# Layout of the split query operand for the attention score matmuls, and the on-chip space that holds it

A Trainium2 kernel in Tile, reviewed for correctness before it was run.

## The reference

~~~python
import math
import jax, jax.numpy as jnp
from jax import lax
import numpy as np
D_MODEL = 1024
BATCH = 1
SEQ = 2048
DEPTH = 1
SSD_INNER = 1024
SSD_HEADS = 16
SSD_HEAD_DIM = 64
SSD_GROUPS = 2
SSD_STATE = 128
SSD_CONV = 4
SSD_CHUNK = 128
SSD_CONV_DIM = SSD_INNER + 2 * SSD_GROUPS * SSD_STATE
CONF_WIDTH = 512
CONF_KERNEL = 31
ATTN_HEADS = 8
ATTN_KV_HEADS = 2
ATTN_HEAD_DIM = 64
ATTN_WIDTH = ATTN_HEADS * ATTN_HEAD_DIM
ATTN_KV_WIDTH = ATTN_KV_HEADS * ATTN_HEAD_DIM
WINDOW = 128
ATTN_BLOCK = 128
N_BUCKETS = 32
MAX_DISTANCE = 128
PLE_DIM = 256
MIX_WIDTH = SSD_INNER + CONF_WIDTH + ATTN_WIDTH
EPS = 1e-6
SPLIT_SIZES = (
    SSD_INNER,
    SSD_CONV_DIM,
    SSD_HEADS,
    2 * CONF_WIDTH,
    CONF_WIDTH,
    ATTN_WIDTH,
    ATTN_KV_WIDTH,
    ATTN_KV_WIDTH,
    ATTN_WIDTH,
)
IN_WIDTH = sum(SPLIT_SIZES)
kernel_name = "hybrid_ssd_conformer_swa_parallel_block"
def rms_norm(x, w):
    xf = x.astype(jnp.float32)
    y = xf * lax.rsqrt(jnp.mean(xf * xf, axis=-1, keepdims=True) + EPS)
    return (y * w.astype(jnp.float32)).astype(x.dtype)
def layer_norm(x, w, b):
    xf = x.astype(jnp.float32)
    mu = jnp.mean(xf, axis=-1, keepdims=True)
    xc = xf - mu
    y = xc * lax.rsqrt(jnp.mean(xc * xc, axis=-1, keepdims=True) + EPS)
    return (y * w.astype(jnp.float32) + b.astype(jnp.float32)).astype(x.dtype)
def causal_depthwise_conv(u, w, b):
    k, c = w.shape
    out = lax.conv_general_dilated(
        u, w[:, None, :].astype(u.dtype), window_strides=(1,), padding=[(k - 1, 0)],
        dimension_numbers=('NWC', 'WIO', 'NWC'), feature_group_count=c)
    return out + b.astype(u.dtype)
def split_columns(u):
    parts, start = [], 0
    for size in SPLIT_SIZES:
        parts.append(u[..., start:start + size])
        start += size
    return parts
def ssd_mixer(z, xbc, dt_raw, conv_w, conv_b, dt_bias, a_log, d_skip, norm_w):
    bsz, seq, _ = xbc.shape
    nc = seq // SSD_CHUNK
    hpg = SSD_HEADS // SSD_GROUPS
    xbc = jax.nn.silu(causal_depthwise_conv(xbc, conv_w, conv_b))
    xs = xbc[..., :SSD_INNER]
    bm = xbc[..., SSD_INNER:SSD_INNER + SSD_GROUPS * SSD_STATE]
    cm = xbc[..., SSD_INNER + SSD_GROUPS * SSD_STATE:]
    x = xs.reshape(bsz, nc, SSD_CHUNK, SSD_GROUPS, hpg, SSD_HEAD_DIM)
    bm = bm.reshape(bsz, nc, SSD_CHUNK, SSD_GROUPS, SSD_STATE)
    cm = cm.reshape(bsz, nc, SSD_CHUNK, SSD_GROUPS, SSD_STATE)
    dt = jax.nn.softplus(dt_raw.astype(jnp.float32) + dt_bias.astype(jnp.float32))
    a = -jnp.exp(a_log.astype(jnp.float32))
    dt = dt.reshape(bsz, nc, SSD_CHUNK, SSD_GROUPS, hpg)
    da = dt * a.reshape(SSD_GROUPS, hpg)
    a_cs = jnp.cumsum(jnp.transpose(da, (0, 1, 3, 4, 2)), axis=-1)
    xdt = x * dt[..., None]
    seg = a_cs[..., :, None] - a_cs[..., None, :]
    causal = jnp.tril(jnp.ones((SSD_CHUNK, SSD_CHUNK), dtype=bool))
    lmat = jnp.exp(jnp.where(causal, seg, -jnp.inf))
    cb = jnp.einsum('bclgn,bcsgn->bcgls', cm, bm)
    y_diag = jnp.einsum('bcgls,bcgrls,bcsgrp->bclgrp', cb, lmat, xdt)
    decay_states = jnp.exp(a_cs[..., -1:] - a_cs)
    states = jnp.einsum('bclgn,bcgrl,bclgrp->bcgrpn', bm, decay_states, xdt)
    a_tot = a_cs[..., -1]
    def step(h, inp):
        st, dec = inp
        return h * jnp.exp(dec)[..., None, None] + st, h
    h0 = jnp.zeros((bsz, SSD_GROUPS, hpg, SSD_HEAD_DIM, SSD_STATE), states.dtype)
    _, h_in = lax.scan(step, h0, (jnp.moveaxis(states, 1, 0), jnp.moveaxis(a_tot, 1, 0)))
    h_in = jnp.moveaxis(h_in, 0, 1)
    y_off = jnp.einsum('bclgn,bcgrpn,bcgrl->bclgrp', cm, h_in, jnp.exp(a_cs))
    y = y_diag + y_off + x * d_skip.reshape(SSD_GROUPS, hpg)[:, :, None]
    y = y.reshape(bsz, seq, SSD_INNER)
    yg = (y * jax.nn.silu(z.astype(y.dtype))).reshape(bsz, seq, SSD_GROUPS, SSD_INNER // SSD_GROUPS)
    yg = yg.astype(jnp.float32)
    yg = yg * lax.rsqrt(jnp.mean(yg * yg, axis=-1, keepdims=True) + EPS)
    return yg.reshape(bsz, seq, SSD_INNER) * norm_w.astype(jnp.float32)
def conformer_conv(u, dw_w, dw_b, ln_w, ln_b):
    glu = u[..., :CONF_WIDTH] * jax.nn.sigmoid(u[..., CONF_WIDTH:])
    h = causal_depthwise_conv(glu, dw_w, dw_b)
    return jax.nn.silu(layer_norm(h, ln_w, ln_b))
def t5_bucket(dist):
    max_exact = N_BUCKETS // 2
    d = jnp.maximum(dist, 0)
    large = max_exact + (jnp.log(jnp.maximum(d, 1).astype(jnp.float32) / max_exact)
                         / math.log(MAX_DISTANCE / max_exact) * (N_BUCKETS - max_exact)).astype(jnp.int32)
    large = jnp.minimum(large, N_BUCKETS - 1)
    return jnp.where(d < max_exact, d, large)
def sliding_window_attention(q, k, v, sinks, rel_bias):
    bsz, seq, _ = q.shape
    nb = seq // ATTN_BLOCK
    grp = ATTN_HEADS // ATTN_KV_HEADS
    q = q.reshape(bsz, nb, ATTN_BLOCK, ATTN_KV_HEADS, grp, ATTN_HEAD_DIM)
    k = k.reshape(bsz, seq, ATTN_KV_HEADS, ATTN_HEAD_DIM)
    v = v.reshape(bsz, seq, ATTN_KV_HEADS, ATTN_HEAD_DIM)
    pad = ((0, 0), (ATTN_BLOCK, 0), (0, 0), (0, 0))
    def band(t):
        prev = jnp.pad(t, pad)[:, :seq].reshape(bsz, nb, ATTN_BLOCK, ATTN_KV_HEADS, ATTN_HEAD_DIM)
        cur = t.reshape(bsz, nb, ATTN_BLOCK, ATTN_KV_HEADS, ATTN_HEAD_DIM)
        return jnp.concatenate([prev, cur], axis=2)
    kb, vb = band(k), band(v)
    s = jnp.einsum('bnqkgd,bnskd->bnkgqs', q, kb).astype(jnp.float32) * (ATTN_HEAD_DIM ** -0.5)
    q_idx = jnp.arange(ATTN_BLOCK)[:, None]
    s_idx = jnp.arange(2 * ATTN_BLOCK)[None, :]
    dist = q_idx + ATTN_BLOCK - s_idx
    bias = rel_bias.astype(jnp.float32)[t5_bucket(dist)]
    bias = jnp.transpose(bias, (2, 0, 1)).reshape(ATTN_KV_HEADS, grp, ATTN_BLOCK, 2 * ATTN_BLOCK)
    blk = jnp.arange(nb)[:, None, None]
    valid = (dist >= 0) & (dist < WINDOW) & ((blk > 0) | (s_idx >= ATTN_BLOCK))
    s = jnp.where(valid[None, :, None, None], s + bias, -jnp.inf)
    sink = sinks.astype(jnp.float32).reshape(1, 1, ATTN_KV_HEADS, grp, 1, 1)
    m = jnp.maximum(jnp.max(s, axis=-1, keepdims=True), sink)
    e = jnp.exp(s - m)
    probs = e / (jnp.sum(e, axis=-1, keepdims=True) + jnp.exp(sink - m))
    o = jnp.einsum('bnkgqs,bnskd->bnqkgd', probs.astype(vb.dtype), vb)
    return o.reshape(bsz, seq, ATTN_WIDTH)
def hybrid_layer(x, p_i, pre_norm_w, w_in, ssd_conv_w, ssd_conv_b, ssd_dt_bias, ssd_a_log, ssd_d,
                 ssd_norm_w, conf_dw_w, conf_dw_b, conf_ln_w, conf_ln_b, attn_sinks, rel_bias,
                 w_out, post_norm_w, ple_proj, ple_gate):
    hn = rms_norm(x, pre_norm_w)
    u = jnp.einsum('bld,de->ble', hn, w_in)
    z, xbc, dt_raw, conf_in, conf_gate, q, k, v, attn_gate = split_columns(u)
    y_ssd = ssd_mixer(z, xbc, dt_raw, ssd_conv_w, ssd_conv_b, ssd_dt_bias, ssd_a_log, ssd_d, ssd_norm_w)
    y_conf = conformer_conv(conf_in, conf_dw_w, conf_dw_b, conf_ln_w, conf_ln_b) * jax.nn.silu(conf_gate)
    y_attn = sliding_window_attention(q, k, v, attn_sinks, rel_bias) * jax.nn.silu(attn_gate)
    y = jnp.concatenate([y_ssd.astype(x.dtype), y_conf.astype(x.dtype), y_attn.astype(x.dtype)], axis=-1)
    h = x + rms_norm(jnp.einsum('ble,ed->bld', y, w_out), post_norm_w)
    gate = jax.nn.sigmoid(jnp.einsum('bld,de->ble', h, ple_gate))
    return h + jnp.einsum('blp,pd->bld', p_i, ple_proj) * gate
def setup_inputs(seed: int = 0) -> dict:
    key = jax.random.key(seed)
    ks = jax.random.split(key, 24)
    f32 = jnp.float32
    nrm = lambda k, shape, scale: jax.random.normal(k, shape, f32) * scale
    dt = jnp.exp(jax.random.uniform(ks[6], (DEPTH, SSD_HEADS), f32) * (math.log(0.1) - math.log(0.001)) + math.log(0.001))
    dt_bias = dt + jnp.log(-jnp.expm1(-dt))
    return {
        "x": nrm(ks[0], (BATCH, SEQ, D_MODEL), 1.0),
        "p": nrm(ks[1], (DEPTH, BATCH, SEQ, PLE_DIM), 1.0),
        "pre_norm_w": 1.0 + nrm(ks[2], (DEPTH, D_MODEL), 0.05),
        "w_in": nrm(ks[3], (DEPTH, D_MODEL, IN_WIDTH), D_MODEL ** -0.5),
        "ssd_conv_w": nrm(ks[4], (DEPTH, SSD_CONV, SSD_CONV_DIM), SSD_CONV ** -0.5),
        "ssd_conv_b": nrm(ks[5], (DEPTH, SSD_CONV_DIM), 0.02),
        "ssd_dt_bias": dt_bias,
        "ssd_a_log": jnp.log(jax.random.uniform(ks[7], (DEPTH, SSD_HEADS), f32, 1.0, 16.0)),
        "ssd_d": 1.0 + nrm(ks[8], (DEPTH, SSD_HEADS), 0.1),
        "ssd_norm_w": 1.0 + nrm(ks[9], (DEPTH, SSD_INNER), 0.05),
        "conf_dw_w": nrm(ks[10], (DEPTH, CONF_KERNEL, CONF_WIDTH), CONF_KERNEL ** -0.5),
        "conf_dw_b": nrm(ks[11], (DEPTH, CONF_WIDTH), 0.02),
        "conf_ln_w": 1.0 + nrm(ks[12], (DEPTH, CONF_WIDTH), 0.05),
        "conf_ln_b": nrm(ks[13], (DEPTH, CONF_WIDTH), 0.02),
        "attn_sinks": nrm(ks[14], (DEPTH, ATTN_HEADS), 0.5),
        "rel_bias": nrm(ks[15], (N_BUCKETS, ATTN_HEADS), 0.1),
        "w_out": nrm(ks[16], (DEPTH, MIX_WIDTH, D_MODEL), MIX_WIDTH ** -0.5),
        "post_norm_w": 1.0 + nrm(ks[17], (DEPTH, D_MODEL), 0.05),
        "ple_proj": nrm(ks[18], (DEPTH, PLE_DIM, D_MODEL), PLE_DIM ** -0.5),
        "ple_gate": nrm(ks[19], (DEPTH, D_MODEL, D_MODEL), D_MODEL ** -0.5),
    }
def reference(x, p, pre_norm_w, w_in, ssd_conv_w, ssd_conv_b, ssd_dt_bias, ssd_a_log, ssd_d,
              ssd_norm_w, conf_dw_w, conf_dw_b, conf_ln_w, conf_ln_b, attn_sinks, rel_bias,
              w_out, post_norm_w, ple_proj, ple_gate):
    h = x
    for i in range(DEPTH):
        h = hybrid_layer(h, p[i], pre_norm_w[i], w_in[i], ssd_conv_w[i], ssd_conv_b[i], ssd_dt_bias[i],
                         ssd_a_log[i], ssd_d[i], ssd_norm_w[i], conf_dw_w[i], conf_dw_b[i], conf_ln_w[i],
                         conf_ln_b[i], attn_sinks[i], rel_bias, w_out[i], post_norm_w[i], ple_proj[i],
                         ple_gate[i]).astype(x.dtype)
    return h
_drawn_inputs = setup_inputs
def setup_inputs(seed=0):
    import zlib
    import numpy as np
    out = dict(_drawn_inputs(seed))
    spreads = {}
    factors = {'ssd_conv_b': 2.913,
     'conf_dw_b': 8.0,
     'conf_ln_w': 5.961,
     'conf_ln_b': 28.598,
     'attn_sinks': 47.797,
     'rel_bias': 30.373,
     'ssd_d': 2.991,
     'ssd_norm_w': 3.397}
    for name, (base, spread) in spreads.items():
        noise = np.random.default_rng([zlib.crc32(name.encode()), seed]).standard_normal(out[name].shape)
        drawn = base * np.exp(spread * noise) if base else spread * noise
        out[name] = __import__('jax').numpy.asarray(drawn.astype(out[name].dtype))
    for name, factor in factors.items():
        out[name] = (out[name] * factor).astype(out[name].dtype)
    return out
~~~

## The kernel before

This version passed the check below.

Parts that the change does not touch are left out, as marked.

~~~python
import math
from contextlib import ExitStack
import concourse.bass as bass
import concourse.tile as tile
from concourse import mybir
from concourse._compat import with_exitstack
F32 = mybir.dt.float32
F32R = mybir.dt.float32r
I32 = mybir.dt.int32
AF = mybir.ActivationFunctionType
ALU = mybir.AluOpType
P = 128
T = 2048
D = 1024
KD = D // P
TC = 512
NCHUNK = T // TC
NB = TC // P
EPS = 1e-6
NEG = -1e30
TILES = (
    ["dt", "k", "v", "B0", "C0", "B1", "C1"]
# ... lines 23 to 30 left out
TIDX = {n: i for i, n in enumerate(TILES)}
# ... lines 32 to 50 left out
NPAR = _n
# ... lines 52 to 67 left out
):
    nc = tc.nc
    V, A, G, PE = nc.vector, nc.scalar, nc.gpsimd, nc.tensor
    const = ctx.enter_context(tc.tile_pool(name="const", bufs=1))
    dram = ctx.enter_context(tc.tile_pool(name="dram", bufs=1, space=bass.MemoryType.DRAM))
    wp = ctx.enter_context(tc.tile_pool(name="wp", bufs=1))
    psum = ctx.enter_context(tc.tile_pool(name="psum", bufs=1, space=bass.MemoryType.PSUM))
    PSB = {"pp": 5, "m": 2, "y": 1}
    def ps(tag):
        return psum.tile([P, TC], F32, tag=tag, name=f"ps_{tag}", bufs=PSB[tag])
    act = ctx.enter_context(tc.tile_pool(name="act", bufs=8))
    wk = ctx.enter_context(tc.tile_pool(name="wk", bufs=1))
    def t512(name, dtype=F32):
        return wk.tile([P, TC], dtype, tag="t", name=name, bufs=10)
    def t1024(name):
        return wk.tile([P, 2 * TC], F32, tag="t4", name=name, bufs=4)
    def pair(t):
        return t.rearrange("p (k t) -> p k t", k=2)
    def act_tiles():
        return act.tile([P, 2, TC], F32R, tag="ah", name="ah"), act.tile([P, 2, TC], F32R, tag="al", name="al")
    y_d = dram.tile([16, P, T], F32, name="y_d")
    cg_d = dram.tile([4, P, T], F32, name="cg_d")
    acs_d = dram.tile([16, T], F32, name="acs_d")
    bias_d = dram.tile([8, P, 384], F32, name="bias_d")
    h_d = dram.tile([8, P, T], F32, name="h_d")
    cst_sb = const.tile([P, 2 * P], F32, name="cst_sb")
# ... lines 94 to 96 left out
    par_sb = const.tile([P, NPAR], F32, name="par_sb")
# ... lines 98 to 101 left out
    ones = const.tile([P, P], F32, name="ones")
# ... lines 103 to 111 left out
    def rsqrt_cols(dst, src, mul, add):
        n = src.shape[1]
        v = wk.tile([P, n], F32, tag="rs_v", name="rs_v", bufs=2)
        V.tensor_scalar(out=v, in0=src, scalar1=mul, scalar2=add, op0=ALU.mult, op1=ALU.add)
        gi = wk.tile([P, n], I32, tag="rs_i", name="rs_i", bufs=2)
        V.tensor_scalar(out=gi, in0=v.bitcast(I32), scalar1=1, scalar2=None, op0=ALU.arith_shift_right)
        g = wk.tile([P, n], F32, tag="rs_g", name="rs_g", bufs=2)
        V.tensor_scalar(out=g.bitcast(I32), in0=gi, scalar1=-1.0, scalar2=float(0x5F3759DF), op0=ALU.mult, op1=ALU.add)
        t = wk.tile([P, n], F32, tag="rs_t", name="rs_t", bufs=2)
# ... lines 121 to 131 left out
    def cols(n=1):
        return wk.tile([P, n * NB], F32, tag="cols", name="cols", bufs=4)
# ... lines 134 to 137 left out
    def make_row(r):
# ... lines 139 to 141 left out
        rt = wk.tile([n, P], F32, tag="rt", name="rt", bufs=2)
        A.copy(rt, pt[0:n, 0:P])
        row = dram.tile([n // NB, TC], F32, tag=f"row{n}", name="row", bufs=12 if n == NB else NCHUNK)
        nc.scalar.dma_start(out=row.rearrange("i (b t) -> (i b) t", t=P), in_=rt)
        return [row[i, :] for i in range(n // NB)]
    def load_row(row, rb_=None):
# ... lines 148 to 150 left out
        return rb_
    def split(hi, lo, src):
        A.copy(hi, src)
        V.tensor_tensor(out=lo, in0=src, in1=hi.bitcast(F32), op=ALU.subtract)
    def load_w(src, nk=KD):
        st = wp.tile([P, KD, P], F32, tag="wst", name="wst", bufs=2)
        nc.sync.dma_start(out=st[:, 0:nk, :], in_=src)
        hi = wp.tile([P, KD, P], F32R, tag="whi", name="whi", bufs=5)
        lo = wp.tile([P, KD, P], F32R, tag="wlo", name="wlo", bufs=5)
        split(hi[:, 0:nk, :], lo[:, 0:nk, :], st[:, 0:nk, :])
        return hi, lo
    def mm3(out, w, acts, nk, start=True, stop=True):
        hi, lo = w
        for k in range(nk):
# ... lines 165 to 167 left out
            PE.matmul(out, lhsT=hi[:, k, :], rhs=ah, start=False, stop=stop and k == nk - 1)
    pending = []
    def advance():
        for g in list(pending):
            if next(g, "end") == "end":
                pending.remove(g)
    def sumsq(tiles):
        ssum = None
        for t in tiles:
            sq = t1024("sq")
            A.activation(sq, t.rearrange("p k t -> p (k t)"), AF.Square)
            if ssum is None:
                ssum = t512("ssum")
                V.tensor_tensor(out=ssum, in0=sq[:, 0:TC], in1=sq[:, TC:2 * TC], op=ALU.add)
            else:
                for kk in range(2):
                    V.tensor_tensor(out=ssum, in0=ssum, in1=sq[:, kk * TC:(kk + 1) * TC], op=ALU.add)
        return ssum
    def load2(src, i, c, name):
        t = pair(t1024(name))
        nc.sync.dma_start(out=t, in_=src[i:i + 2, :, c * TC:(c + 1) * TC].rearrange("k p t -> p k t"))
        return t
    ring_b = {}
    def put(dst, i, src, late=False):
        if late:
            hi, lo = (ring_b["pool"].tile([P, 2, TC], F32R, tag=n, name=n) for n in ("bh", "bl"))
        else:
            hi, lo = act_tiles()
        split(hi, lo, src)
        for kk in range(2):
            dst[i + kk] = (hi[:, kk, :], lo[:, kk, :])
    srow = [{} for _ in range(NCHUNK)]
    def stats(c):
        sums = []
        for g in range(2):
            sums.append(sumsq([load2(y_d, 4 * g + i, c, "ysd") for i in (0, 2)]))
            yield
        cv = [load2(y_d, 8 + i, c, "cvo") for i in (0, 2)]
        sm = t512("csum")
        V.tensor_tensor(out=sm, in0=cv[0][:, 0, :], in1=cv[0][:, 1, :], op=ALU.add)
        for i in range(2):
# ... lines 209 to 229 left out
    def prep(c, ys):
# ... lines 231 to 244 left out
        for i in range(2):
# ... lines 246 to 249 left out
            for kk in range(2):
                n = 2 * i + kk
                A.activation(th[:, kk, :], cv[:, kk, :], AF.Tanh, scale=pc("lnw", n), bias=pc("lnb", n))
                A.activation(cv[:, kk, :], cv[:, kk, :], AF.Identity, scale=pc("lnw", n), bias=pc("lnb", n))
            V.scalar_tensor_tensor(out=cv, in0=th, scalar=1.0, in1=cv, op0=ALU.add, op1=ALU.mult)
            cg = load2(cg_d, 2 * i, c, "cgl")
            V.scalar_tensor_tensor(out=cv, in0=cg, scalar=0.5, in1=cv, op0=ALU.mult, op1=ALU.mult)
            put(ys, 12 + 2 * i, cv, True)
            yield
    def post(c, o_sb, ssum):
# ... lines 260 to 275 left out
    def prep_h(c, hs, pr):
        for k in (0, 2, 4, 6):
            put(hs, k, load2(h_d, k, c, "hf"))
        put(pr, 0, load2(pT, 0, c, "pf"), True)
        yield
    YS = [[None] * 16 for _ in range(NCHUNK)]
    HS = [([None] * KD, [None] * 2) for _ in range(NCHUNK)]
    with ExitStack() as c1:
        per = c1.enter_context(tc.tile_pool(name="per", bufs=1))
        tp = c1.enter_context(tc.tile_pool(name="tp", bufs=1))
        halS = per.tile([P, 12, 3], F32, name="halS")
        V.memset(halS, 0.0)
        halC = per.tile([P, 4, 30], F32, name="halC")
        V.memset(halC, 0.0)
        hcar = per.tile([P, 8, P], F32, name="hcar")
# ... lines 291 to 308 left out
        def gl_tile():
            return tp.tile([P, 30 + 2 * TC], F32, tag="gl", name="gl", bufs=2)
        def acc_tile():
            return tp.tile([P, 2 * TC], F32, tag="acc", name="acc", bufs=1)
        def add_weighed(c, x_, i):
            hi, lo = act_tiles()
            for kk in range(2):
                w = pc("prew", 2 * i + kk)
                A.mul(hi[:, kk, :], x_[:, kk, :], w)
                V.scalar_tensor_tensor(out=lo[:, kk, :], in0=x_[:, kk, :], scalar=w, in1=hi[:, kk, :].bitcast(F32), op0=ALU.mult, op1=ALU.subtract)
                hn[c].append((hi[:, kk, :], lo[:, kk, :]))
        def sumsq_x(xs):
            ssum = t512("ssum")
            for k in range(KD):
                sq = ssum if k == 0 else t512("sq")
                A.activation(sq, xs[k // 2][:, k % 2, :], AF.Square)
                if k:
                    V.tensor_tensor(out=ssum, in0=ssum, in1=sq, op=ALU.add)
            return ssum
        def pre_stats(c):
            ss = tp.tile([P, NB], F32, tag="xss", name="xss", bufs=1)
# ... lines 330 to 339 left out
            (rows[c],) = make_row(r)
        def add_pair(c, src):
            hi, lo = act_tiles()
            split(hi, lo, src)
            for kk in range(2):
                hn[c].append((hi[:, kk, :], lo[:, kk, :]))
        def pre_apply(c):
            flush(1000)
# ... lines 348 to 354 left out
        def proj(ws, c):
            outs = [ps("pp") for _ in ws]
            for k in range(KD):
                ah, al = hn[c][k]
                for (hi, lo), o_ in zip(ws, outs):
                    PE.matmul(o_, lhsT=hi[:, k, :], rhs=al, start=k == 0, stop=False)
                    PE.matmul(o_, lhsT=lo[:, k, :], rhs=ah, start=False, stop=False)
                    PE.matmul(o_, lhsT=hi[:, k, :], rhs=ah, start=False, stop=k == KD - 1)
                if (k + 1) * len(ws) % 4 == 0 and k < KD - 1:
                    yield
# ... lines 365 to 367 left out
        def dt_tile():
            st = wp.tile([P, KD, P], F32, tag="wst", name="wst", bufs=2)
            nc.sync.dma_start(out=st, in_=w_in[TIDX["dt"]])
            hi = wp.tile([P, KD, P], F32R, tag="whi", name="whi", bufs=5)
            both = wp.tile([P, KD, P], F32R, tag="wlo", name="wlo", bufs=5)
# ... lines 373 to 376 left out
        def proj_dt(w, c):
            hi, both = w
            out = ps("pp")
            for k in range(KD):
                ah, al = hn[c][k]
                PE.matmul(out, lhsT=hi[:, k, :], rhs=al, start=k == 0, stop=False)
                PE.matmul(out, lhsT=both[:, k, :], rhs=ah, start=False, stop=k == KD - 1)
            return out
        def evict(out, pj, rs_):
# ... lines 386 to 389 left out
        def ssd_conv(pj, ci, rs_=None):
            raw = tp.tile([P, 3 + TC], F32, tag="raw", name="raw", bufs=3)
            A.copy(raw[:, 0:3], halS[:, ci, :])
            evict(raw[:, 3:3 + TC], pj, rs_)
            A.copy(halS[:, ci, :], raw[:, TC:TC + 3])
            v = t512("cv")
            A.activation(v, raw[:, 3:3 + TC], AF.Identity, bias=pc("scb", ci), scale=pc("scw", ci * 4 + 3))
            for k in range(3):
                V.scalar_tensor_tensor(out=v, in0=raw[:, k:k + TC], scalar=pc("scw", ci * 4 + k), in1=v, op0=ALU.mult, op1=ALU.add)
            th = t512("cth")
            A.activation(th, v, AF.Tanh)
            V.scalar_tensor_tensor(out=v, in0=th, scalar=1.0, in1=v, op0=ALU.add, op1=ALU.mult)
            return v
        def silu2(pj, name):
            t = t512(name)
            A.activation(t, pj, AF.Tanh, scale=0.5)
            V.scalar_tensor_tensor(out=t, in0=t, scalar=1.0, in1=pj, op0=ALU.add, op1=ALU.mult)
            return t
        def transposes(src):
            pt = ps("m")
            for b in range(NB):
                PE.transpose(pt[:, b * P:(b + 1) * P], src[:, b * P:(b + 1) * P], ident)
            return pt
        def group_tiles():
            return tuple(per.tile([P, 2 * TC], F32, tag=n, name=n, bufs=1) for n in ("Bn", "CT", "CBm"))
        def bc_front(g, p, c, wB, wC, tiles, rs_=None):
# ... lines 416 to 419 left out
            cT = ssd_conv(pC, 10 + g, rs_)
            pending.append(bc_back(p, bT, cT, *tiles))
            yield
        def bc_back(p, bT, cT, Bn, CT, CBm):
            sl = slice(p * TC, (p + 1) * TC)
            yield
            A.copy(CT[:, sl], cT)
# ... lines 427 to 430 left out
            for b in range(NB):
                bs = slice(b * P, (b + 1) * P)
                PE.matmul(pcb[:, bs], lhsT=bT[:, bs], rhs=cT[:, bs], start=True, stop=True)
            V.tensor_tensor(
                out=CBm[:, sl].rearrange("p (b l) -> p b l", l=P),
# ... lines 436 to 439 left out
        def bias_tables():
            oh = t512("oh")
            nc.sync.dma_start(out=oh[0:33, 0:384], in_=onehot)
            rb = per.tile([33, 8], F32, name="rb")
            V.memset(rb, NEG)
            nc.sync.dma_start(out=rb[0:32, :], in_=relb)
            for h in range(8):
                rbb = t512("rbb")[0:33, 0:P]
                V.tensor_copy(rbb, rb[:, h:h + 1].to_broadcast([33, P]))
                pb = ps("m")
                PE.matmul(pb[:, 0:384], lhsT=rbb, rhs=oh[0:33, 0:384], start=True, stop=True)
                gr = t512("gr")
                A.copy(gr[:, 0:384], pb[:, 0:384])
                nc.sync.dma_start(out=bias_d[h], in_=gr[:, 0:384])
                if h % 2:
                    yield
        def dt_back(half, p, dT, dtr, tabs):
# ... lines 457 to 473 left out
            NH = 2 * NB * 16
# ... lines 475 to 477 left out
            xr = fl(dtr)
            s1, s2, s3 = t512("sp")[:, 0:NH], t512("sp")[:, 0:NH], t512("sp")[:, 0:NH]
            V.scalar_tensor_tensor(out=s1, in0=xr, scalar=-1.0, in1=xr, op0=ALU.mult, op1=ALU.max)
            A.activation(s1, s1, AF.Exp, scale=-1.0)
# ... lines 482 to 490 left out
            V.scalar_tensor_tensor(out=fl(dt), in0=s3, scalar=2.0, in1=s1, op0=ALU.mult, op1=ALU.add)
            da = t512("da")[:, 0:NH].rearrange("p (b h) -> p b h", h=16)
            V.scalar_tensor_tensor(
                out=da,
# ... lines 495 to 502 left out
            pm = ps("m")
            PE.matmul(pm[:, 0:NH], lhsT=tri, rhs=fl(da), start=True, stop=True)
            PE.matmul(pm[:, NH:2 * NH], lhsT=ones, rhs=fl(da), start=True, stop=True)
            A.copy(fl(acs), pm[:, 0:NH])
            A.activation(fl(eat), pm[:, NH:2 * NH], AF.Exp)
# ... lines 508 to 510 left out
            pm2 = ps("m")
            PE.transpose(pm2[:, 0:P], fl(acs), ident)
            aT = t512("aT")
            A.copy(aT[:, 0:P], pm2[:, 0:P])
            for b in range(2 * NB):
                cb = half * 2 * NB + b
                nc.sync.dma_start(out=acs_d[:, cb * P:(cb + 1) * P], in_=aT[b * 16:(b + 1) * 16, 0:P])
        def v_back(c, vT):
            yield
            pt = transposes(vT)
            vN[c] = per.tile([P, TC], F32, tag="vN", name="vN", bufs=2)
            A.copy(vN[c], pt)
        def k_store(c, pk, rs_):
            ks = pk
            if rs_ is not None:
                ks = t512("ks")
                evict(ks, pk, rs_)
            kh, kl = t512("kh", F32R), t512("kl", F32R)
            split(kh, kl, ks)
            kT[c] = [per.tile([P, TC], F32R, tag=n, name=n, bufs=2) for n in ("K0", "K1")]
            for hh in range(2):
                r, o_ = slice(64 * hh, 64 * hh + 64), slice(64 - 64 * hh, 128 - 64 * hh)
                nc.sync.dma_start(out=kT[c][hh][r, :].bitcast(F32), in_=kh[r, :].bitcast(F32))
                nc.sync.dma_start(out=kT[c][hh][o_, :].bitcast(F32), in_=kl[r, :].bitcast(F32))
        def head_front(half, p, c, w0, tiles, dtr, tabs, rs_=None):
            if p == 0:
# ... lines 537 to 541 left out
            if p == 0:
                k_store(c, pk, rs_)
            vT = t512("vT")
            evict(vT, pv, rs_)
            pending.append(v_back(c, vT))
            dT = t512("dT")
            evict(dT, pd, rs_)
            pending.append(dt_back(half, p, dT, dtr, tabs))
            yield
            if p == 0:
                w0["C0"] = wtile("C0")
            else:
                w0["k"] = wtile("k")
            yield from bc_front(0, p, c, w0["B0"], w0["C0"], tiles, rs_)
            if p == 1:
                (pk,) = yield from proj([w0["k"]], c)
                k_store(c, pk, None)
                yield
        def conf_front(j, p, c, wa, wb, wg, gl):
            o_ = 30 + p * TC
            (pb,) = yield from proj([wb], c)
            th = t512("gth")
            A.activation(th, pb, AF.Tanh, scale=0.5)
            yield
            (pa,) = yield from proj([wa], c)
            if p == 0:
                A.copy(gl[:, 0:30], halC[:, j, :])
            V.scalar_tensor_tensor(out=gl[:, o_:o_ + TC], in0=th, scalar=1.0, in1=pa, op0=ALU.add, op1=ALU.mult)
            if p == 1:
                A.copy(halC[:, j, :], gl[:, 2 * TC:2 * TC + 30])
                conv_q.append(conf_conv(j, c, gl))
            yield
            (pg,) = yield from proj([wg], c)
            g2 = silu2(pg, "cg2")
            nc.sync.dma_start(out=cg_d[j, :, c * TC:(c + 1) * TC], in_=g2)
            yield
        def conf_conv(j, c, gl):
            acc = acc_tile()
            A.activation(acc, gl[:, 30:30 + 2 * TC], AF.Identity, bias=pc("ccb", j), scale=pc("ccw", j * 31 + 30))
            for k in range(30):
                V.scalar_tensor_tensor(out=acc, in0=gl[:, k:k + 2 * TC], scalar=pc("ccw", j * 31 + k), in1=acc, op0=ALU.mult, op1=ALU.add)
                if k < 29:
                    yield
            nc.sync.dma_start(out=y_d[8 + j, :, (c - 1) * TC:(c + 1) * TC], in_=acc)
            yield
        def attn_bias(j):
            bias = tp.tile([P, 2, 2 * P], F32, tag="bias", name="bias", bufs=1)
            for hh in range(2):
                src = bias_d[j + 4 * hh].rearrange("a b -> (a b)")[P - 1:P - 1 + P * 383]
                nc.sync.dma_start(out=bias[:, hh, :], in_=src.rearrange("(q s) -> q s", s=383)[:, 0:2 * P])
            return bias
        def attn_front(j, p, c, bias, wq, wg):
            (pq,) = yield from proj([wq], c)
            qh, ql = t512("qh", F32R), t512("ql", F32R)
            A.mul(qh, pq, 0.125)
            V.scalar_tensor_tensor(out=ql, in0=pq, scalar=0.125, in1=qh.bitcast(F32), op0=ALU.mult, op1=ALU.subtract)
            qq = [t512("qq", F32R), t512("qq", F32R)]
            for hh in range(2):
                for o_ in range(2):
                    nc.scalar.dma_start(out=qq[hh][64 * o_:64 * o_ + 64, :].bitcast(F32), in_=qh[64 * hh:64 * hh + 64, :].bitcast(F32))
            yield
            (pg,) = yield from proj([wg], c)
            g2 = silu2(pg, "ag2")
            pending.append(attn_back(j, c, bias, qq, ql, g2))
            yield
        def prev(c, i):
            if c % 2 == 0:
                return kv_tail[i]
            t = kT[c - 1][i] if i < 2 else vN[c - 1]
            return t[:, TC - P:TC]
        def keep_tail(c):
            for i in range(3):
                t = per.tile([P, P], F32 if i == 2 else F32R, name=f"tail{i}")
                A.copy(t, vN[c][:, TC - P:TC] if i == 2 else kT[c][i][:, TC - P:TC].bitcast(F32))
                kv_tail.append(t)
        def attn_back(j, c, bias, qq, ql, g2):
            S, mx, den, nm = {}, {}, {}, {}
            def small(tag):
                return tp.tile([P, 4], F32, tag=tag, name=tag, bufs=2)
            def k0_of(b):
                return P if c == 0 and b == 0 else 0
            def scores(u):
                pss = [ps("m"), ps("m")]
                S[u] = t1024("S").rearrange("p (b h s) -> p b h s", b=2, h=2)
                mx[u], den[u], nm[u] = small("mx"), small("den"), small("nm")
                for hh in range(2):
                    for bb in range(2):
                        b = 2 * u + bb
                        r = slice(64 * hh, 64 * hh + 64)
                        qs = slice(b * P, (b + 1) * P)
                        o_ = pss[hh][:, bb * 256:(bb + 1) * 256]
                        if b > 0:
                            parts = [(o_, kT[c][hh][:, (b - 1) * P:(b + 1) * P])]
                        else:
                            parts = [(o_[:, P:2 * P], kT[c][hh][:, 0:P])]
                            if c > 0:
                                parts.append((o_[:, 0:P], prev(c, hh)))
                        for out, kk in parts:
                            PE.matmul(out, lhsT=qq[hh][:, qs], rhs=kk, start=True, stop=False)
                            PE.matmul(out, lhsT=ql[r, qs], rhs=kk[r, :], start=False, stop=True)
                for hh in range(2):
                    for bb in range(2):
                        k0 = k0_of(2 * u + bb)
                        V.tensor_tensor_reduce(
                            out=S[u][:, bb, hh, k0:],
                            in0=pss[hh][:, bb * 256 + k0:(bb + 1) * 256],
                            in1=bias[:, hh, k0:],
                            scale=1.0,
                            scalar=pc("sink", j + 4 * hh),
                            op0=ALU.add,
                            op1=ALU.max,
                            accum_out=mx[u][:, bb * 2 + hh:bb * 2 + hh + 1],
                        )
            def softmax(u):
                V.tensor_scalar(out=nm[u], in0=mx[u], scalar1=-1.0, scalar2=None, op0=ALU.mult)
                es = small("es")
                so = _par["sink"][0] + j
                V.tensor_tensor(
                    out=es.rearrange("p (b h) -> p b h", h=2),
                    in0=nm[u].rearrange("p (b h) -> p b h", h=2),
                    in1=par_sb[:, so:so + 5:4].unsqueeze(1).to_broadcast([P, 2, 2]),
                    op=ALU.add,
                )
                A.activation(es, es, AF.Exp)
                for bb in range(2):
                    k0 = k0_of(2 * u + bb)
                    for hh in range(2):
                        i = bb * 2 + hh
                        A.activation(S[u][:, bb, hh, k0:], S[u][:, bb, hh, k0:], AF.Exp, bias=nm[u][:, i:i + 1], accum_out=den[u][:, i:i + 1])
                rd = small("rd")
                V.tensor_tensor(out=rd, in0=den[u], in1=es, op=ALU.add)
                V.tensor_scalar(out=rd, in0=rd, scalar1=2.0, scalar2=None, op0=ALU.mult)
                V.reciprocal(out=rd, in_=rd)
                for bb in range(2):
                    k0 = k0_of(2 * u + bb)
                    for hh in range(2):
                        i = bb * 2 + hh
                        V.tensor_scalar(out=S[u][:, bb, hh, k0:], in0=S[u][:, bb, hh, k0:], scalar1=rd[:, i:i + 1], scalar2=None, op0=ALU.mult)
            pTs = {}
            def turn(u):
                for bb in range(2):
                    b = 2 * u + bb
                    first = c == 0 and b == 0
                    pt = ps("m")
                    for hh in range(2):
                        for kk in range(1 if first else 0, 2):
                            PE.transpose(pt[:, (hh * 2 + kk) * P:(hh * 2 + kk + 1) * P], S[u][:, bb, hh, kk * P:(kk + 1) * P], ident)
                    pTs[b] = t512("pT")
                    if first:
                        for hh in range(2):
                            s_ = slice((hh * 2 + 1) * P, (hh * 2 + 2) * P)
                            A.copy(pTs[b][:, s_], pt[:, s_])
                    else:
                        A.copy(pTs[b], pt)
            def mix(u, po):
                for bb in range(2):
                    b = 2 * u + bb
                    first = c == 0 and b == 0
                    for kk in range(1 if first else 0, 2):
                        for hh in range(2):
                            r = slice(64 * hh, 64 * hh + 64)
                            if kk == 1:
                                vv = vN[c][:, b * P + 64 * hh:b * P + 64 * hh + 64]
                            elif b > 0:
                                vv = vN[c][:, (b - 1) * P + 64 * hh:(b - 1) * P + 64 * hh + 64]
                            else:
                                vv = prev(c, 2)[:, 64 * hh:64 * hh + 64]
                            PE.matmul(
                                po[r, b * P:(b + 1) * P],
                                lhsT=vv,
# ... lines 712 to 728 left out
            mix(1, po)
            V.tensor_tensor(out=g2, in0=po, in1=g2, op=ALU.mult)
            nc.sync.dma_start(out=y_d[12 + j, :, c * TC:(c + 1) * TC], in_=g2)
        def ssd_front(q, p, c, wx, wz, tiles, tabs):
            h0 = 2 * q
# ... lines 734 to 740 left out
            z2 = silu2(pz, "z2")
            pending.append(ssd_back(q, p, c, Ab, xv, z2, tiles, tabs))
            yield
        def ssd_back(q, p, c, Ab, xv, z2, tiles, tabs):
            Bn, CT, CBm = tiles
            dt, acs, eat, dec = tabs
            h0 = 2 * q
            sl = slice(p * TC, (p + 1) * TC)
            def v4(t):
                return t.rearrange("p (b h d) -> p b h d", b=NB, h=2)
# ... lines 751 to 754 left out
            pt = transposes(xv)
            xd = t512("xd")
            V.tensor_tensor(out=v4(xd), in0=v4(pt), in1=bc(dt), op=ALU.mult)
            xw = t512("xw")
            V.tensor_tensor(out=v4(xw), in0=v4(xd), in1=bc(dec), op=ALU.mult)
            eA = t1024("eA")
            A.activation(eA, Ab, AF.Exp)
            for hh in range(2):
                for b in range(NB):
                    o_ = hh * TC + b * P
                    A.activation(Ab[:, o_:o_ + P], Ab[:, o_:o_ + P], AF.Relu, scale=-1.0, bias=acs[:, p * NB + b, h0 + hh:h0 + hh + 1])
            A.activation(Ab, Ab, AF.Exp, scale=-1.0)
            yield
            pst = ps("m")
            for b in range(NB):
                bs = slice(b * P, (b + 1) * P)
                PE.matmul(pst[:, bs], lhsT=Bn[:, p * TC + b * P:p * TC + (b + 1) * P], rhs=xw[:, bs], start=True, stop=True)
            H = tp.tile([P, NB - 1, P], F32, tag="H", name="H", bufs=1)
            hin = [hcar[:, q, :]] + [H[:, b, :] for b in range(NB - 1)]
            def state(b):
                nxt = hin[b + 1] if b < NB - 1 else hcar[:, q, :]
                for hh in range(2):
                    d_ = slice(64 * hh, 64 * hh + 64)
                    V.scalar_tensor_tensor(
                        out=nxt[:, d_],
# ... lines 780 to 791 left out
            for b in range(NB):
                bs = slice(b * P, (b + 1) * P)
                for hh in range(2):
                    r = slice(64 * hh, 64 * hh + 64)
                    PE.matmul(py[r, bs], lhsT=xd[:, b * P + 64 * hh:b * P + 64 * hh + 64], rhs=Ab[:, hh * TC + b * P:hh * TC + (b + 1) * P], start=True, stop=False)
                for hh in range(2):
                    r = slice(64 * hh, 64 * hh + 64)
                    PE.matmul(py[r, bs], lhsT=hin[b][:, 64 * hh:64 * hh + 64], rhs=eA[:, hh * TC + b * P:hh * TC + (b + 1) * P], start=False, stop=True)
            state(NB - 1)
            V.scalar_tensor_tensor(out=xv, in0=xv, scalar=pc("sd", q), in1=py, op0=ALU.mult, op1=ALU.add)
            V.tensor_tensor(out=xv, in0=xv, in1=z2, op=ALU.mult)
            nc.sync.dma_start(out=y_d[q, :, c * TC:(c + 1) * TC], in_=xv)
        TAPS = {"A": 3, "C": 1, "S": 2, "G": 1}
        for half in range(2):
# ... lines 806 to 822 left out
            dtr = tp.tile([P, 2 * NB, 16], F32, tag="dtr", name="dtr", bufs=1)
            tabs = tuple(tp.tile([P, 2 * NB, 16], F32, tag=n, name=n, bufs=1) for n in ("dt", "acs", "eat", "dec"))
            gB[0] = group_tiles()
            front = head_front(half, 0, chunks[0], w0, gB[0], dtr, tabs, rs_)
            if half == 0:
                next(front)
                (rows[0],) = make_row(rstd_cols(ssum, 1.0 / D, EPS))
                rs_.append(load_row(rows[0]))
                for _ in pre_stats(1):
                    pass
# ... lines 833 to 840 left out
            if half == 0:
                pending.append(bias_tables())
            for unit in ("C0", "A0", "S0", "S1", "C1", "A1", "S2", "S3", "G1", "C2", "A2", "S4", "S5", "C3", "A3", "S6", "S7"):
                kind, j = unit[0], int(unit[1])
# ... lines 845 to 854 left out
                else:
                    gB[1] = group_tiles()
                    wts = (wtile("B1"), wtile("C1"), gB[1])
                    front = bc_front
                for p, c in enumerate(chunks):
                    drive(front(j, p, c, *wts), TAPS[kind])
                    if half == 0 and unit == "S7" and p == 0:
                        pre_apply(2)
                    if half == 1 and unit == "S7" and p == 0:
                        tail = prep(0, YS[0])
                        pending.append(tail)
                    if half == 1 and unit == "C2" and p == 0:
                        pending.append(stats(0))
                if half == 0 and unit == "A3":
                    keep_tail(1)
                if half == 0 and unit in ("A2", "C3"):
                    pending.append(pre_stats(j))
        for g in pending:
            if g is not tail:
                for _ in g:
                    pass
        pending[:] = [tail]
        flush(1000)
    with ExitStack() as c2:
        ring_b["pool"] = c2.enter_context(tc.tile_pool(name="ringb", bufs=4))
        op = c2.enter_context(tc.tile_pool(name="op", bufs=5))
        while pending:
            advance()
        for c in range(NCHUNK):
            ys = YS[c]
            o_sb = [None] * 4
            ssum = op.tile([P, TC], F32, tag="osum", name="osum", bufs=1)
# ... lines 887 to 889 left out
            for n, (dp, kg) in enumerate(steps):
# ... lines 891 to 894 left out
                for kk in range(4):
                    yh, yl = ys[4 * kg + kk]
                    first, last = kg + kk == 0, kg == 3 and kk == 3
                    for dd in range(2):
                        i = 2 * kk + dd
                        PE.matmul(pj[dd], lhsT=hi[:, i, :], rhs=yl, start=first, stop=False)
                        PE.matmul(pj[dd], lhsT=lo[:, i, :], rhs=yh, start=False, stop=False)
                        PE.matmul(pj[dd], lhsT=hi[:, i, :], rhs=yh, start=False, stop=last)
                advance()
                if c + 1 < NCHUNK and n == 1:
                    pending.append(stats(c + 1))
                if c + 1 < NCHUNK and n == 11:
                    pending.append(prep(c + 1, YS[c + 1]))
                if c + 1 == NCHUNK and n == 8:
                    pending.append(prep_h(0, *HS[0]))
                if kg < 3:
                    continue
                o_sb[dp] = op.tile([P, 2, TC], F32, tag="o", name="o_sb")
# ... lines 913 to 918 left out
                else:
                    for dd in range(2):
                        V.tensor_tensor(out=ssum, in0=ssum, in1=sq[:, dd, :], op=ALU.add)
            while len(pending) and c + 1 < NCHUNK and YS[c + 1][15] is None:
                advance()
            pending.append(post(c, o_sb, ssum))
        for c in range(NCHUNK):
            cs = slice(c * TC, (c + 1) * TC)
            hs, pr = HS[c]
            for d in range(KD):
                wg = load_w(w_gate[d])
                wl = load_w(w_ple[d], 2)
                hr = t512("hr")
                nc.sync.dma_start(out=hr, in_=h_d[d, :, cs])
                pg = ps("pp")
                mm3(pg, wg, lambda k: hs[k], KD)
                pe = ps("pp")
                mm3(pe, wl, lambda k: pr[k], 2)
                gt = t512("gt")
                A.activation(gt, pg, AF.Tanh, scale=0.5)
                V.scalar_tensor_tensor(out=gt, in0=gt, scalar=1.0, in1=pe, op0=ALU.add, op1=ALU.mult)
# ... lines 940 to 942 left out
                if d == 3 and c + 1 < NCHUNK:
                    pending.append(prep_h(c + 1, *HS[c + 1]))
def _bucket_onehot(np):
    oh = np.zeros((33, 384), np.float32)
# ... lines 947 to 955 left out
def kernel(**inputs):
    import numpy as np
    import concourse.bacc as _bacc
    import concourse.tile as _tile
    from concourse import mybir as _mybir
# ... lines 961 to 982 left out
    for n, i in TIDX.items():
        o = 0
        for s, m in off[n]:
            w_in[i, :, :, o:o + m] = w[:, s:s + m].reshape(KD, P, m).transpose(1, 0, 2)
            o += m
    wo = f["w_out"][0]
    rows = list(range(1536))
    for j in range(4):
        rows += list(range(1536 + 64 * j, 1600 + 64 * j)) + list(range(1792 + 64 * j, 1856 + 64 * j))
    rows = rows[1536:] + rows[:1536]
    w_out = wo[rows].reshape(4, 4, P, 4, 2, P).transpose(3, 0, 2, 1, 4, 5).reshape(4, 4, P, KD, P)
    w_gate = f["ple_gate"][0].reshape(KD, P, KD, P).transpose(2, 1, 0, 3)
    w_ple = f["ple_proj"][0].reshape(2, P, KD, P).transpose(2, 1, 0, 3)
    def rep(a):
        return np.broadcast_to(a[None, :], (P, a.shape[0]))
    parts = {
        "prew": cols(f["pre_norm_w"][0], 8),
        "scw": f["ssd_conv_w"][0].reshape(4, 12, P).transpose(2, 1, 0).reshape(P, 48),
        "scb": cols(f["ssd_conv_b"][0], 12),
        "snw": cols(f["ssd_norm_w"][0], 8),
        "sd": cols(np.repeat(f["ssd_d"][0], 64), 8),
        "ccw": f["conf_dw_w"][0].reshape(31, 4, P).transpose(2, 1, 0).reshape(P, 124),
        "ccb": cols(f["conf_dw_b"][0], 4),
        "lnw": cols(f["conf_ln_w"][0], 4),
        "lnb": cols(f["conf_ln_b"][0], 4),
        "postw": cols(f["post_norm_w"][0], 8),
        "dtb": rep(f["ssd_dt_bias"][0]),
        "alog": rep(f["ssd_a_log"][0]),
        "sink": rep(f["attn_sinks"][0]),
    }
    par = np.concatenate([parts[n] for n in _par], axis=1)
    cst = np.concatenate([np.eye(P, dtype=np.float32), np.triu(np.ones((P, P), np.float32))], axis=1)
    host = {
        "xT": f["x"][0].T.reshape(KD, P, T),
        "x": f["x"][0],
        "pT": f["p"][0, 0].T.reshape(2, P, T),
        "w_in": w_in,
        "w_out": w_out,
        "w_gate": w_gate,
        "w_ple": w_ple,
        "par": par,
        "relb": f["rel_bias"],
        "onehot": _bucket_onehot(np),
        "cst": cst,
    }
    nc = _bacc.Bacc("TRN2", target_bir_lowering=False, num_devices=1)
    arrays, args = {}, []
    for name, a in host.items():
        a = np.ascontiguousarray(a)
        arrays[f"in_{name}_dram"] = a
        args.append(nc.dram_tensor(f"in_{name}_dram", a.shape, _mybir.dt.from_np(a.dtype), kind="ExternalInput").ap())
    args.append(nc.dram_tensor("out_0_dram", (KD, P, T), _mybir.dt.from_np(np.dtype("float32")), kind="ExternalOutput").ap())
    with _tile.TileContext(nc) as tc:
        hybrid_block_kernel(tc, *args)
    r = _run(nc, [arrays], core_ids=[0])
    o = r.results[0]["out_0_dram"]
    return np.ascontiguousarray(o.reshape(D, T).T).reshape(1, T, D)
~~~

## The change

The change stores both the rounded query `qh` and its residual `ql` as paired tiles that carry each head's 64 rows twice, once in each partition half. Every score block then becomes two full 128-row matmuls against the key tile that stacks key high and key low parts, in place of one full and one half-height matmul. The residual now also meets the low part of the key. The new tiles get their own three-slot tag, and the DMA scratch is reduced to make room for them.

~~~diff
--- before.py
+++ after.py
@@ -589,21 +589,25 @@
             for hh in range(2):
                 src = bias_d[j + 4 * hh].rearrange("a b -> (a b)")[P - 1:P - 1 + P * 383]
                 nc.sync.dma_start(out=bias[:, hh, :], in_=src.rearrange("(q s) -> q s", s=383)[:, 0:2 * P])
             return bias
+        def qpair(name):
+            return tp.tile([P, 2, TC], F32R, tag="qd", name=name, bufs=3)
         def attn_front(j, p, c, bias, wq, wg):
             (pq,) = yield from proj([wq], c)
             qh, ql = t512("qh", F32R), t512("ql", F32R)
             A.mul(qh, pq, 0.125)
             V.scalar_tensor_tensor(out=ql, in0=pq, scalar=0.125, in1=qh.bitcast(F32), op0=ALU.mult, op1=ALU.subtract)
-            qq = [t512("qq", F32R), t512("qq", F32R)]
-            for hh in range(2):
-                for o_ in range(2):
-                    nc.scalar.dma_start(out=qq[hh][64 * o_:64 * o_ + 64, :].bitcast(F32), in_=qh[64 * hh:64 * hh + 64, :].bitcast(F32))
+            qq = [qpair("qh2"), qpair("ql2")]
+            for o_ in range(2):
+                r = slice(64 * o_, 64 * o_ + 64)
+                for t, src in zip(qq, (qh, ql)):
+                    for hh in range(2):
+                        nc.scalar.dma_start(out=t[r, hh, :].bitcast(F32), in_=src[64 * hh:64 * hh + 64, :].bitcast(F32))
             yield
             (pg,) = yield from proj([wg], c)
             g2 = silu2(pg, "ag2")
-            pending.append(attn_back(j, c, bias, qq, ql, g2))
+            pending.append(attn_back(j, c, bias, qq, g2))
             yield
         def prev(c, i):
             if c % 2 == 0:
                 return kv_tail[i]
@@ -613,9 +617,9 @@
             for i in range(3):
                 t = per.tile([P, P], F32 if i == 2 else F32R, name=f"tail{i}")
                 A.copy(t, vN[c][:, TC - P:TC] if i == 2 else kT[c][i][:, TC - P:TC].bitcast(F32))
                 kv_tail.append(t)
-        def attn_back(j, c, bias, qq, ql, g2):
+        def attn_back(j, c, bias, qq, g2):
             S, mx, den, nm = {}, {}, {}, {}
             def small(tag):
                 return tp.tile([P, 4], F32, tag=tag, name=tag, bufs=2)
             def k0_of(b):
@@ -626,9 +630,8 @@
                 mx[u], den[u], nm[u] = small("mx"), small("den"), small("nm")
                 for hh in range(2):
                     for bb in range(2):
                         b = 2 * u + bb
-                        r = slice(64 * hh, 64 * hh + 64)
                         qs = slice(b * P, (b + 1) * P)
                         o_ = pss[hh][:, bb * 256:(bb + 1) * 256]
                         if b > 0:
                             parts = [(o_, kT[c][hh][:, (b - 1) * P:(b + 1) * P])]
@@ -636,10 +639,10 @@
                             parts = [(o_[:, P:2 * P], kT[c][hh][:, 0:P])]
                             if c > 0:
                                 parts.append((o_[:, 0:P], prev(c, hh)))
                         for out, kk in parts:
-                            PE.matmul(out, lhsT=qq[hh][:, qs], rhs=kk, start=True, stop=False)
-                            PE.matmul(out, lhsT=ql[r, qs], rhs=kk[r, :], start=False, stop=True)
+                            for i, t in enumerate(qq):
+                                PE.matmul(out, lhsT=t[:, hh, qs], rhs=kk, start=i == 0, stop=i == 1)
                 for hh in range(2):
                     for bb in range(2):
                         k0 = k0_of(2 * u + bb)
                         V.tensor_tensor_reduce(
@@ -1024,9 +1027,9 @@
         "relb": f["rel_bias"],
         "onehot": _bucket_onehot(np),
         "cst": cst,
     }
-    nc = _bacc.Bacc("TRN2", target_bir_lowering=False, num_devices=1)
+    nc = _bacc.Bacc("TRN2", target_bir_lowering=False, num_devices=1, dynamic_dma_scratch_size=1024)
     arrays, args = {}, []
     for name, a in host.items():
         a = np.ascontiguousarray(a)
         arrays[f"in_{name}_dram"] = a
~~~

## The check

The check is the build for the chip, then a run in the instruction-level simulator with its race detector on. The run must end, and the outputs must be finite and agree with the reference within bounds. The ways it can end:

A. it passes
B. a data race: two accesses to the same memory (SBUF, PSUM or DRAM) that nothing orders, a PSUM bank conflict among them
C. a semaphore race: a wait that different increments can meet, or an increment or clear that is not ordered with a wait and can change what the wait sees
D. deadlock or hang: instructions wait on each other for ever, whether the build finds the cycle, the simulator stops, or the run times out
E. NaN or inf turns up in an output or on the way
F. wrong values: finite, but they differ from the reference by more than the check allows
G. a read of memory that was never written or still holds another tile's data, or an access out of bounds
H. the build refuses the kernel: no space, an operand or instruction that the hardware rules do not allow, or a check of the builder such as low-precision accumulation
I. the chip stops the program with an error

## The review, before the run

**Space.** This is the place that deserves the least trust.
- `qpair` adds `[P, 2, TC]` F32R tiles of 4 KiB per partition, with `bufs=3`, so 12 KiB. The `"t"` tag keeps its 10 slots, so nothing is given back there.
- The visible pools were already close to full. `wp` is about 48 KiB, `act` 64, `wk` about 38, `per` about 30, and `tp` 25 or more.
- The Trainium skill's SBUF page puts the descriptor scratch at 16 KiB of the 224 KiB per partition. `dynamic_dma_scratch_size=1024` would return 15 KiB, so the net change is about 3 KiB in the kernel's favour, whatever the earlier margin was.
- Two things are not shown: that the builder accepts this argument at this size, and that no left-out line issues a GpSimd DMA needing a larger ring. Every visible `dma_start` is on `nc.sync` or `nc.scalar`. The skill's "DMA: Bandwidth & Descriptors" page says that path keeps no descriptor ring in SBUF.

**Slots of `qd`.**
- Each `attn_front` takes two tiles, so trip p=1 finds one free slot. Its `ql2` waits until a tile of trip p=0 is released, which happens after `scores(1)` of that trip.
- `scores(1)` needs two `"m"` banks, one `"t4"` tile and the small tiles. None of these depends on the new `ql2`.
- The p=1 `attn_back` is appended later and stands behind p=0 in `pending`, so its `"m"` and `"t4"` requests follow in code order.
- While `ql2` waits, it keeps `ql` of p=1 in the `"t"` tag. With the two `g2` tiles that makes about 3 of 10. The old code held `qh`, `ql`, two `qq` and `g2` per trip from the same tag, so pressure there falls.
- The DMAs sit on the ACT queue, but other ready ACT work can be placed ahead of a DMA whose slot is not free. No cycle was found.

**Initialisation.** The loops over `o_`, `(qh, ql)` and `hh` issue eight DMAs. They cover both 64-row halves and both `hh` planes of each tile. The slice `t[:, hh, qs]` therefore reads only written bytes. First writes come in the order `qh2`, `ql2`.

**Ordering.** Source tiles, destination tiles and matmuls are all pool tiles. Tile therefore orders the A.mul/V result before the DMAs and the DMAs before PE. The eight destinations are disjoint.

**Indices and numerics.**
- `k_store` puts `kh` of head `hh` at rows `64*hh` and `kl` in the other half. Each half of `t[:, hh, :]` holds the query rows of head `hh`.
- The 128-row contraction of `qh2` gives qh·kh + qh·kl. That of `ql2` gives ql·kh + ql·kl. The sum is (qh+ql)·(kh+kl), and the only added term is the small ql·kl. The 0.125 scale is already in both parts.
- `prev(c, hh)` returns columns of the same stacked tile or its saved tail, so the block boundary is also right.

**PSUM.**
- Each `out` gets `start=i == 0, stop=i == 1`, and the two matmuls run back to back. The next block's start clears only the written bits in that bank, not data, as the skill's "PSUM — Partial Sum Buffer" page states.
- Earlier blocks are complete by then and keep their sums. For `c == 0`, `b == 0`, columns 0 to 127 stay unwritten, but `k0_of` still skips them.

**Dtypes and shapes.**
- Both operands are F32R with a contiguous last dimension, 128 stationary columns and 128 or 256 moving columns.
- DMA through `.bitcast(F32)` moves rounded bits unchanged, as the old `qq` did. Engine writes to `qh` and `ql` remain F32R.

**Names.** `ql` is removed from both the `attn_back` signature and its call. The dropped `r` in `scores` has no remaining use there, and `mix` defines its own. `qpair` is defined before use in the same scope, and `tp` is still open.

**Chances.** A 0.84, B 0.01, C 0.005, D 0.04, E 0.005, F 0.02, G 0.01, H 0.06, I 0.01.

Forecast: A

## The result

The version passed the check. It also gave the right result on a Trainium2 chip.

## An earlier try

An earlier version of this change deadlocked:

~~~text
DeadlockException: Deadlock detected!
Tile bias_9921 (needed by I-9922, InstDMACopy from kernel.py::591) is waiting for a slot of tag 'bias' (without tag= or offset=, a tile's tag is its name) of pool 'tp' (bufs=1); all of that tag's slots are held by bias_8756.
Tile sq_8817 (needed by I-8818, InstActivation from kernel.py::178) is waiting for a slot of tag 't4' of pool 'wk' (bufs=4); all of that tag's slots are held by cvo_8663, cvo_8665, qh2_8805, ql2_8806.
Tile ps_pp_9450 (needed by I-9451, InstMatmult from kernel.py::360) is waiting for a slot of tag 'pp' of pool 'psum' (bufs=5); all of that tag's slots are held by ps_pp_8828, ps_pp_8884, ps_pp_9007, ps_pp_9216, ps_pp_9387.
Tile whi_9926 (needed by I-9928, InstTensorCopy from kernel.py::153) is waiting for a slot of tag 'whi' (without tag= or offset=, a tile's tag is its name) of pool 'wp' (bufs=5); all of that tag's slots are held by whi_9437, whi_9443, whi_9698, whi_9704, whi_9710.
Tile wst_10203 (needed by I-10204, InstDMACopy from kernel.py::157) is waiting for a slot of tag 'wst' (without tag= or offset=, a tile's tag is its name) of pool 'wp' (bufs=2); all of that tag's slots are held by wst_9924, wst_9930.
[cut]
~~~

From that version to this one:

~~~diff
--- before.py
+++ after.py
@@ -585,19 +585,19 @@
             nc.sync.dma_start(out=y_d[8 + j, :, (c - 1) * TC:(c + 1) * TC], in_=acc)
             yield
         def attn_bias(j):
             bias = tp.tile([P, 2, 2 * P], F32, tag="bias", name="bias", bufs=1)
             for hh in range(2):
                 src = bias_d[j + 4 * hh].rearrange("a b -> (a b)")[P - 1:P - 1 + P * 383]
                 nc.sync.dma_start(out=bias[:, hh, :], in_=src.rearrange("(q s) -> q s", s=383)[:, 0:2 * P])
             return bias
         def qpair(name):
-            return wk.tile([P, 2 * TC], F32R, tag="t4", name=name, bufs=4).rearrange("p (h t) -> p h t", h=2)
+            return tp.tile([P, 2, TC], F32R, tag="qd", name=name, bufs=3)
         def attn_front(j, p, c, bias, wq, wg):
             (pq,) = yield from proj([wq], c)
             qh, ql = t512("qh", F32R), t512("ql", F32R)
             A.mul(qh, pq, 0.125)
             V.scalar_tensor_tensor(out=ql, in0=pq, scalar=0.125, in1=qh.bitcast(F32), op0=ALU.mult, op1=ALU.subtract)
             qq = [qpair("qh2"), qpair("ql2")]
             for o_ in range(2):
                 r = slice(64 * o_, 64 * o_ + 64)
                 for t, src in zip(qq, (qh, ql)):
@@ -1022,19 +1022,19 @@
         "w_in": w_in,
         "w_out": w_out,
         "w_gate": w_gate,
         "w_ple": w_ple,
         "par": par,
         "relb": f["rel_bias"],
         "onehot": _bucket_onehot(np),
         "cst": cst,
     }
-    nc = _bacc.Bacc("TRN2", target_bir_lowering=False, num_devices=1)
+    nc = _bacc.Bacc("TRN2", target_bir_lowering=False, num_devices=1, dynamic_dma_scratch_size=1024)
     arrays, args = {}, []
     for name, a in host.items():
         a = np.ascontiguousarray(a)
         arrays[f"in_{name}_dram"] = a
         args.append(nc.dram_tensor(f"in_{name}_dram", a.shape, _mybir.dt.from_np(a.dtype), kind="ExternalInput").ap())
     args.append(nc.dram_tensor("out_0_dram", (KD, P, T), _mybir.dt.from_np(np.dtype("float32")), kind="ExternalOutput").ap())
     with _tile.TileContext(nc) as tc:
         hybrid_block_kernel(tc, *args)
     r = _run(nc, [arrays], core_ids=[0])
~~~

## Which parts matter

Each of these was run through the same check:

- the change without its part at lines 598 to 601 (from `qq = [t512("qq", F32R), t512("qq", F32R)]`) of the kernel before: was refused by the build ("IndexError: too many indices for AP: access pattern is 2-dimensional, but 3 were indexed /   line 303, in drive: advance() /   line 172, in advance: if next(g, "end") == "end":")
- the change without its part at lines 640 to 1028 (from `PE.matmul(out, lhsT=qq[hh][:, qs], rhs=kk, start=True, stop=False)`) of the kernel before: was refused by the build ("IndexError: slice (Some(0), Some(128), None) for dimension 1 is out of range [0, 2] for [128, 2, 512] /   line 303, in drive: advance() /   line 172, in advance: if next(g, "end") == "end":")

## Why

**Which tag holds the paired tiles.** The earlier try decides this. It had the same DMAs, as far as its diff shows, but `qpair` drew from tag `t4` (`bufs=4`), which `sumsq` and the scores tile `S` also use. The build stopped with `sq_8817` waiting on `t4`, whose slots were held by `cvo_8663, cvo_8665, qh2_8805, ql2_8806`.

By number the four holders come before the waiter, so none of them waits in line behind it. The cycle runs through their releases:
- The two `cvo` tiles are `stats`'s convolution tiles. The natural reading is that this `sq` is the square of them, so they cannot be released until it runs. The lines that would confirm it are left out.
- `qh2` and `ql2` are read only in `scores`. `attn_front` yields after the DMAs and runs `proj([wg], c)` before `pending.append(attn_back(j, c, bias, qq, g2))`, so other pending work such as `stats` can be traced in between.
- `scores(u)` also needs `S[u] = t1024("S")` from `t4`. Traced later, that `S` comes after `sq` in the tag's order.
- The `m` tag has two banks and `scores(0)` takes both. They drain only by writing `S`, so `scores(1)`, the last reader of the paired tiles, cannot finish.

The other printed waits (`bias`, `pp`, `whi`, `wst`) fit a pile-up behind this. The report is cut, and they were not traced one by one.

**Why the new tag breaks the cycle.** `tag="qd", name=name, bufs=3` serves only `qpair`. The paired tiles no longer occupy a `t4` slot, so `sq` and then `S` can proceed. While both tiles of trip p=0 are still held, trip p=1 fills the third slot with `qh2`, and its `ql2` waits for one of them. Those tiles are released by matmuls that need `m` and `t4` and do not themselves need a later `qd` tile. That nothing ahead of them in `m` or `t4` needs one rests on the build passing, since the yields inside `attn_back` are left out. Whether two slots would do was not run.

**The layout is one contract.** The tile shape, the DMAs and the matmul index must change together.
- Without lines 598 to 601 the old flat tiles met `t[:, hh, qs]`, and the build refused: `access pattern is 2-dimensional, but 3 were indexed`.
- Without lines 640 to 1028 the new tiles met `qq[hh][:, qs]`, and the build refused: `dimension 1 is out of range [0, 2] for [128, 2, 512]`.

**Numerics.** `in_=src[64 * hh:64 * hh + 64, :]` copies head `hh` into both halves `r`, while `kT[c][hh]` stacks key high and key low parts. The two full-height matmuls give (qh+ql)·(kh+kl). A source slice of `64 * o_` would still meet each head's key high part with that head's query, but its key low part with the other head's, so the scores would be finite and wrong only in the small `kl` terms (not run).

`start=i == 0` clears the written bits once per block, and the second matmul adds. On the chip, a start on both would drop the high part (not run). Blocks sharing the bank are complete before the next start.

**Initialisation and ordering.** Eight DMAs per trip fill both halves and both `hh` planes. Omitting one `o_` would leave half of the contraction unwritten (not run). All operands are pool tiles, so Tile orders source writes, DMAs and matmuls.

**What stays open.** The new tag takes 12 KiB per partition, and `dynamic_dma_scratch_size=1024` arrived in the same step. No run that got past tracing has one without the other. The second run above dropped the scratch argument too, but failed on an index while tracing, so it does not show whether the space was needed.

## On a chip

A simulator pass alone would leave open whether a 1024 scratch setting is enough for every DMA on the chip. The chip run gave the right result, which answers this for the inputs it was given. In the code every visible `dma_start` is on `nc.sync` or `nc.scalar`; nothing shown covers the left-out lines.

## The review in hindsight

The forecast was right. The deciding step was in "Slots of `qd`": `scores(1)` needs `"m"`, `"t4"` and small tiles, and "None of these depends on the new `ql2`". The earlier try confirms that this is the question to ask, since its paired tiles shared `t4` with `S` and deadlocked.

Three flaws are real.
- The review did not say why a separate tag matters, while the one failure seen, in the earlier try, lay in tag sharing. Its doubt about space was fair on what was printed.
- The statement that the p=1 `attn_back` "stands behind p=0 in `pending`, so its `"m"` and `"t4"` requests follow in code order" leaves out the other pending generators. `advance` steps every pending generator once, so the requests of `stats` can interleave with theirs. By the ids, interleaving of this kind put `sq` after the paired tiles in the earlier try; that `S` came later still is inferred from the code.
- The 15 KiB return assumes a unit for the scratch argument that no line shows. The review flagged that the builder's acceptance was unknown, but still used the figure.

## What to carry to other kernels

When a long-lived tile is moved to another pool tag, list every other tile of that tag that is first written between this tile's write and its last read. If the last reader itself needs a slot of the same tag, later in code order, the tile can block its own release; the earlier try did this with `t4`, and a separate tag passed. With generators, take the order from where each `yield` lets other work in. When a tile's rank changes, change allocation, fill and matmul index together; here the build refused both half-changes.
